# A change to a kernel

A Trainium2 kernel in raw Bass. Each change is traced through the code before it is run; then its result is given, and at the end why.

## The inputs

From the reference program:

~~~python
D_MODEL = 1024
BATCH = 1
SEQ = 256
DEPTH = 2
N_MIXERS = 2
N_ATTN_LAYERS = (DEPTH + 1) // 2
N_CONV_LAYERS = DEPTH // 2
N_HEADS = 8
QK_NOPE_DIM = 128
QK_ROPE_DIM = 64
QK_HEAD_DIM = QK_NOPE_DIM + QK_ROPE_DIM
V_HEAD_DIM = 128
Q_LORA_RANK = 768
KV_LORA_RANK = 256
ROPE_THETA = 10000.0
Q_BLOCK = 128
CONV_WIDTH = 31
CONV_DIM = D_MODEL
N_EXPERTS = 16
N_GROUPS = 4
EXPERTS_PER_GROUP = N_EXPERTS // N_GROUPS
TOP_K = 2
EXPERT_FF = 512
NORM_EPS = 1e-6
kernel_name = 'hybrid_mla_conformer_grouped_moe'
~~~

The reference program's inputs, by name, type and shape:

~~~text
x: float32 [1, 256, 1024]
c: float32 [1, 1024]
positions: int32 [1, 256]
ada_w: float32 [2, 1024, 6144]
ada_b: float32 [2, 6144]
norm1_g: float32 [2, 1024]
norm2_g: float32 [2, 1024]
mla_w_dqkv: float32 [1, 1024, 1088]
mla_q_norm_g: float32 [1, 768]
mla_w_uq: float32 [1, 768, 1536]
mla_kv_norm_g: float32 [1, 256]
mla_w_ukv: float32 [1, 256, 2048]
mla_qk_q_g: float32 [1, 192]
mla_qk_k_g: float32 [1, 192]
mla_w_o: float32 [1, 1024, 1024]
conv_pw1_w: float32 [1, 1024, 2048]
conv_pw1_b: float32 [1, 2048]
conv_dw_w: float32 [1, 31, 1024]
conv_dw_b: float32 [1, 1024]
conv_ln_g: float32 [1, 1024]
conv_ln_b: float32 [1, 1024]
conv_pw2_w: float32 [1, 1024, 1024]
conv_pw2_b: float32 [1, 1024]
router_w: float32 [1024, 16]
router_bias: float32 [16]
moe_w_gate: float32 [2, 16, 1024, 512]
moe_w_up: float32 [2, 16, 1024, 512]
moe_w_down: float32 [2, 16, 512, 1024]
~~~

## The kernel

This version passes the check below. Parts that the changes do not touch are left out, as marked.

~~~python
from contextlib import ExitStack
import concourse.bass as bass
from concourse import mybir
P = 128
D = 1024
T = 256
KD = D // P
NT = T // P
HEADS = 8
PAIRS = HEADS // 2
NOPE = 128
ROPE = 64
QK = NOPE + ROPE
VD = 128
QR = 768
KVR = 256
KQ = QR // P
KKV = KVR // P
TAPS = 31
PADL = TAPS - 1
E = 16
# ... lines 22 to 31 left out
PIECE = 2048
PBUF = 3
MAXB = E + 3
NTAB = 2 * MAXB + 2
# ... lines 36 to 48 left out
for _name, _n in (("ident", P), ("ones", P), ("before", P), ("causal", 3 * P), ("rot", P), ("iota", SLOTS),
# ... lines 50 to 55 left out
ACT = mybir.ActivationFunctionType
AX = mybir.AxisListType.X
F32 = mybir.dt.float32
I32 = mybir.dt.int32
F32R = mybir.dt.float32r
TWO_PI = 6.283185307179586
PI_A = 6.28125
PI_B = 0.0019350051879882812
PI_C = TWO_PI - PI_A - PI_B
MAGIC = 12582912.0
POOL_ADA = [4, 6, 8, 10, 12, 14, 16, 18, 19, 20, 22]
DVE_ADA = [a for a in range(24) if a not in POOL_ADA]
ADA_GROUPS = ((0, 4), (4, 12), (12, 19), (19, 24))
ADA_ORDER = (0, 1, 2, 3, 5, 4, 7, 6, 9, 8, 11, 10, 13, 12, 15, 14, 17, 16, 18, 19, 20, 21, 22, 23)
ADA_MIXER1 = 19
def pieces_of(u):
    return 3 if u == ("dqkv", 1) else 2
# ... lines 73 to 80 stand in the diff
    return first, second
def build(nc, xT, vec, con, rbias, pos, ada_w, w_dqkv, w_uq, w_ukv, w_o, pw1, pw2, w_gate, w_up, w_down, out):
    ctx = ExitStack()
    with ctx:
        def sb(name, shape, dt=F32):
            return ctx.enter_context(nc.sbuf_tensor(name, shape, dt))
        def sem(name):
            return ctx.enter_context(nc.semaphore(name))
        PS = ctx.enter_context(nc.psum_tensor("ps", [P, 8, 512], F32))
        ring = [sb(f"ring{s}", [P, SLOT_F]) for s in range(RING)]
        piece_hi = [sb(f"piece_hi{s}", [P, PIECE], F32R) for s in range(PBUF)]
        piece_lo = [sb(f"piece_lo{s}", [P, PIECE], F32R) for s in range(PBUF)]
        RX = sb("acts_split", [P, 2 * KD * T], F32R)
        XT = sb("XT", [P, KD, T])
        hT = sb("hT", [P, KD, T])
        V = sb("vecs", [P, NVEC])
        C = sb("consts", [P, NCON])
# ... lines 98 to 101 left out
        rstd = sb("rstd", [P, 512])
        root = sb("root", [P, 512])
        eps = sb("eps", [P, 2])
        tab = sb("block_table", [1, 2, NTAB], I32)
# ... lines 106 to 123 left out
        latT = view(3072, 9, T)
# ... lines 125 to 140 left out
        small = view(5120, 2048)
# ... lines 142 to 157 left out
        def ada_acc(a):
            if a in POOL_ADA:
                return pool_acc[:, POOL_ADA.index(a) % 2, :]
            b = DVE_ADA.index(a) % 2
# ... lines 162 to 166 left out
        ident, ones = con_("ident"), con_("ones")
# ... lines 168 to 175 left out
        ada_summed, ada_pooled = sems("ada_summed ada_pooled")
        silu_c, ada_done, ada_stored, mods_ready = sems("silu_c ada_done ada_stored mods_ready")
        dve_seq, pool_seq, eps_ready = sems("dve_seq pool_seq eps_ready")
        resid = sem("residual_updated")
        norm_sq, norm_sum, norm_root, norm_scaled, h_ready, xh_ready, xl_ready = sems(
            "norm_sq norm_sum norm_root norm_scaled h_ready xh_ready xl_ready")
        angles, tables = sems("rope_angles rope_tables")
        item_done, item_stored = sems("item_done item_stored")
        lat_sum, lat_root, lat_ready, lath_ready, latl_ready = sems("lat_sum lat_root lat_ready lath_ready latl_ready")
# ... lines 185 to 195 left out
        logits_done, scores_ready, picks_ready, counts_done, count_rows, offs_done, slots_ready, rows_done, table_ready = sems(
            "logits_done scores_ready picks_ready counts_done count_rows offs_done slots_ready rows_done table_ready")
# ... lines 198 to 206 left out
        pieces = [[(u, i) for u in units[ph] if u[0] != "ada" for i in range(pieces_of(u))] for ph in (0, 1)]
        def unit_shape(kind, i):
            if kind == "dqkv":
                return (KD, (512, 576)[i])
            return {"ada": (KD, 512), "ukv": (2, 2048), "uq": (KQ, 512), "wo": (KD, 512), "pw1": (KD, 512),
# ... lines 212 to 215 left out
        def unit_source(kind, i):
            if kind == "ada":
                l, j = divmod(i, 12)
                return ada_w[l].rearrange("(k p) n -> p k n", p=P)[:, :, j * 512:(j + 1) * 512]
            w = {"dqkv": w_dqkv, "ukv": w_ukv, "uq": w_uq, "wo": w_o, "pw1": pw1, "pw2": pw2}[kind]
# ... lines 221 to 223 left out
        def piece_cols(kind, i, j):
            if kind == "dqkv" and i == 1:
                return (0, 256), (256, 512), (512, 576)
            return {"ukv": ((0, 1024), (1024, 2048))}.get(kind, ((0, 256), (256, 512)))
# ... lines 228 to 232 left out
        def mixer_piece(mx, n):
            (kind, i), j = pieces[mx][n]
            raw = piece_raw(kind, i, j)
            if raw.shape[2] == ROPE:
                raw = raw.unsqueeze(2).to_broadcast([P, KD, 2, ROPE])
                hi, lo = (x.rearrange("p k (a n) -> p k a n", n=ROPE) for x in piece_bufs(n, KD, P))
            else:
                hi, lo = piece_bufs(n, raw.shape[1], raw.shape[2])
            return raw, hi, lo, (kind, i), j
        def moe_piece(j, i, end=False):
# ... lines 243 to 250 left out
            hi, lo = (x[b // 2][:, at:at + PIECE // 2].rearrange("p (k n) -> p k n", n=512)
                      for x in (piece_hi, piece_lo))
            return raw, hi, lo
# ... lines 254 to 265 left out
        def after(j, n=1):
# ... lines 267 to 274 left out
        def _(sp):
            def wait_consumed(mx, n):
                ph = 2 * mx
                us = units[mx]
                if us[n][0] == "ada" and us[n][1] in POOL_ADA:
                    sp.wait_ge(pool_used[mx], sum(u[0] == "ada" and u[1] in POOL_ADA for u in us[:n + 1]))
                else:
                    sp.wait_ge(raw_used[mx], sum(not (u[0] == "ada" and u[1] in POOL_ADA) for u in us[:n + 1]))
# ... lines 283 to 321 left out
                def step(j, final=False):
                    def expert(j):
                        return sp.value_load(tab[0:1, l, bass.ds(nth(j), 1)] if j[0] is not None else
                                             tab[0:1, l, j[1]:j[1] + 1], min_val=0, max_val=E - 1)
                    if not final:
                        e = expert(after(j))
                    for i in range(3):
                        if (i == 2 and j[0] is None and j[1] == 1) or (i < 2 and final):
                            continue
                        if i == 2:
                            e = expert(j)
                        for half in range(2):
                            sp.wait_ge(lo_ready[2 * l + 1], upto(j, 3 if final else 4 * i + 2 * half + 1))
                            expert_unit(l, e, i, half, 0 if final else i)
# ... lines 336 to 355 left out
        def _(pe):
            mm = nc.tensor.matmul
            tr = nc.tensor.transpose
            def mm3(dst, lhs, rhs, start, stop):
                mm(dst, lhs[0], rhs[0], start=start, stop=False)
                mm(dst, lhs[1], rhs[0], start=False, stop=False)
                return mm(dst, lhs[0], rhs[1], start=False, stop=stop)
            def ada(i):
                a = ADA_ORDER[i]
                if a in POOL_ADA:
                    pe.wait_ge(ada_pooled, POOL_ADA.index(a) + 1)
                else:
                    pe.wait_ge(ada_summed, DVE_ADA.index(a) + 1)
                group = [g for g, (first, _) in enumerate(ADA_GROUPS) if first == i]
                if group and group[0]:
                    pe.wait_ge(ada_stored, group[0])
                for m in range(4):
                    ins = mm(PS[:, 7, 4 * a + m:4 * a + m + 1], ada_acc(a)[:, m * P:(m + 1) * P], ones[:, 0:1],
                             start=True, stop=True)
                ins.then_inc(ada_done, 1)
            def norm_sums(n):
                for i in range(4):
                    pe.wait_ge(norm_sq, 4 * n + i + 1)
                    for k in (2 * i, 2 * i + 1):
                        ins = mm(PS[:, 4, 0:T], ones, norm_squares(n)[:, k, :], start=(k == 0), stop=(k == KD - 1))
# ... lines 381 to 390 left out
            def lat():
                for n in range(5):
                    hi, lo = piece_bufs(n, KD, 256 if n < 4 else P)
# ... lines 394 to 398 left out
                    for m in range(2 if n < 4 else 1):
                        for k in range(KD):
# ... lines 401 to 403 left out
                            if n < 4:
                                ins = mm3(PS[:, b, m * T:(m + 1) * T],
                                          (hi[:, k, m * P:(m + 1) * P], lo[:, k, m * P:(m + 1) * P]), x,
                                          k == 0, k == KD - 1)
                            else:
                                ins = mm3(PS[:, 4, 0:T], (hi[:, k, :], lo[:, k, :]), x, k == 0, k == KD - 1)
# ... lines 410 to 413 left out
                for m in range(KQ):
                    mm(PS[:, 5, 0:T], ones, sq[:, m, :], start=(m == 0), stop=(m == KQ - 1))
                for m in range(KKV):
                    ins = mm(PS[:, 5, T:2 * T], ones, sq[:, KQ + m, :], start=(m == 0), stop=(m == KKV - 1))
                ins.then_inc(lat_sum, 1)
                pe.wait_ge(kpe_scaled, 1)
                mm(PS[:, 6, 0:T], con_("rot"), ropetmp[:, 1, :], start=True, stop=True).then_inc(kpe_rot, 1)
            def kv_piece(half):
                n = 5 + half
                _, hi, lo, _, _ = mixer_piece(0, n)
                piece_in(0, n)
                if half == 0:
                    pe.wait_ge(latl_ready, 1)
                lat = lambda k, c: (xh[:, KQ + k, c], xl[:, KQ + k, c])
                for pair in range(2):
                    b = item_bank()
                    for a in range(2):
                        c = 256 * (2 * pair + a)
                        for k in range(KKV):
                            ins = mm3(PS[:, b, a * T:(a + 1) * T], (hi[:, k, c:c + NOPE], lo[:, k, c:c + NOPE]),
                                      lat(k, slice(0, T)), k == 0, k == KKV - 1)
                    ins.then_inc(item_done, 1)
                for t in range(NT):
                    b = item_bank()
                    for k in range(KKV):
                        w = [x[:, k, :].rearrange("p (h c) -> p h c", c=256)[:, :, NOPE:] for x in (hi, lo)]
# ... lines 440 to 444 left out
            def q_piece(i):
                n = 7 + i
                _, hi, lo, _, _ = mixer_piece(0, n)
                piece_in(0, n)
                if i == 0:
                    pe.wait_ge(latl_ready, 4)
                b = item_bank()
                for a in range(2):
                    for k in range(KQ):
                        ins = mm3(PS[:, b, a * T:(a + 1) * T], (hi[:, k, a * P:(a + 1) * P], lo[:, k, a * P:(a + 1) * P]),
# ... lines 455 to 458 left out
            def k_stats():
                pe.wait_ge(item_stored, 13)
                pe.wait_ge(krope_ready, 1)
                for h in range(HEADS):
                    mm(PS[0:HEADS, 5, 0:T], con_("hsel", HEADS, HEADS * h), sq[:, h, :], start=(h == 0), stop=False)
                mm(PS[0:HEADS, 5, 0:T], con_("kpesel", HEADS), kpe_sq, start=False, stop=True).then_inc(k_sum, 1)
            def k_broadcast():
                pe.wait_ge(k_recip, 1)
                for i in range(PAIRS):
                    if i >= 2:
                        pe.wait_ge(bc_used, i - 1)
                    for a in range(2):
                        row = con_("ident", 1, 2 * i + a, HEADS).to_broadcast([HEADS, P])
                        ins = mm(PS[:, 5 + i % 2, a * T:(a + 1) * T], row, rstd[0:HEADS, 0:T], start=True, stop=True)
                    ins.then_inc(bc_done, 1)
            def q_stats():
                pe.wait_ge(item_stored, 19)
                pe.wait_ge(bc_used, PAIRS)
                for h in range(HEADS):
                    mm(PS[0:HEADS, 5, 0:T], con_("hsel", HEADS, HEADS * h), sq[:, h, :], start=(h == 0), stop=False)
                for g in range(PAIRS):
                    ins = mm(PS[0:HEADS, 5, 0:T], con_("psel", HEADS, HEADS * g), sq_rope[:, g, :], start=False,
                             stop=(g == PAIRS - 1))
                ins.then_inc(q_sum, 1)
                for i in range(2):
                    for a in range(2):
                        ins = mm(PS[:, i, a * T:(a + 1) * T], con_("rot"), qr[:, 2 * i + a, :], start=True, stop=True)
                    ins.then_inc(q_rot, 1)
                pe.wait_ge(q_recip, 1)
                for t in range(NT):
                    ins = tr(PS[:, 6, t * HEADS:(t + 1) * HEADS], rstd[0:HEADS, t * P:(t + 1) * P],
                             C[0:HEADS, CC["ident"]:CC["ident"] + HEADS])
                ins.then_inc(q_turned, 1)
            def attn_scores(h):
# ... lines 493 to 499 left out
                for qb, at, n in ((0, 0, P), (1, P, 2 * P)):
                    q = slice(qb * P, (qb + 1) * P)
                    mm(b[:, at:at + n], qn[:, h, q], kn[:, h, 0:n], start=True, stop=False)
                    ins = mm(b[:, at:at + n], qr[r, g, q], kr[r, g, 0:n], start=False, stop=True)
                ins.then_inc(s_done, 1)
            def attn_values(h):
                pe.wait_ge(p_ready, h + 1)
                if h >= 2:
                    pe.wait_ge(pt_stored, h - 1)
                for i in range(3):
                    ins = tr(PS[:, 2 + h % 2, i * P:(i + 1) * P], attn_p[:, h % 2, i * P:(i + 1) * P], ident)
                ins.then_inc(pt_done, 1)
                pe.wait_ge(pt_stored, h + 1)
                if h >= 2:
                    pe.wait_ge(ol_ready, h - 1)
                else:
                    pe.wait_ge(rq_ready, 1)
                pt = attn_pt[:, h % 2, :]
                b = PS[:, 5 + h % 2, :]
                mm(b[:, 0:T], vt[:, 0, h * VD:(h + 1) * VD], pt[:, 0:T], start=True, stop=False)
                mm(b[:, P:T], vt[:, 1, h * VD:(h + 1) * VD], pt[:, T:T + P], start=False,
# ... lines 521 to 527 stand in the diff
                    for m in range(2):
                        for k in range(KD):
                            if i == 0 and m == 0:
                                free(k)
                            ins = mm3(PS[:, i, m * T:(m + 1) * T],
                                      (hi[:, k, m * P:(m + 1) * P], lo[:, k, m * P:(m + 1) * P]),
                                      (xh[:, k, :], xl[:, k, :]), k == 0, k == KD - 1)
                    ins.then_inc(proj_done[mx], 1)
                    pe.wait_ge(proj_done[mx], i + 1)
                    pe.sem_inc(piece_used[2 * mx], 1)
            def mixer0():
                pe.wait_ge(con_in, 16)
                pe.wait_ge(vec_in, 16)
                norm_sums(0)
                for a in range(4):
                    ada(a)
                lat()
                kv_piece(0)
                ada(4)
                kv_piece(1)
                ada(5)
                k_stats()
                for i in range(6):
# ... lines 551 to 553 left out
                    if i:
                        ada(5 + i)
                q_stats()
                for h in range(HEADS):
# ... lines 558 to 560 left out
                    if h in (2, 5):
                        ada(11 + h // 3)
                attn_values(HEADS - 1)
                ada(13)
                project(0, 13, lambda k: pe.wait_ge(ol_ready, k + 1))
            def conv(c):
# ... lines 567 to 571 left out
                for j in range(PE_TAPS):
                    ins = mm(PS[:, CONV_BANKS[c // 2], at:at + T], diag[:, c % 2, j, :], upad[:, c, j:j + T], start=(j == 0),
                             stop=(j == PE_TAPS - 1))
                ins.then_inc(conv_pe, 1)
            def mixer1():
                norm_sums(2)
                for n in range(8):
                    i, half = divmod(n, 2)
                    _, hi, lo, _, _ = mixer_piece(1, n)
# ... lines 581 to 584 left out
                    for m in range(2):
                        for k in range(KD):
                            if n == 0 and m == 0:
                                pe.wait_ge(xl_ready, 4 + k // 2 + 1)
                            ins = mm3(PS[:, b, m * T:(m + 1) * T],
                                      (hi[:, k, m * P:(m + 1) * P], lo[:, k, m * P:(m + 1) * P]),
# ... lines 591 to 594 left out
                    if half and i in (1, 2):
                        conv(2 * i - 2)
                        conv(2 * i - 1)
                        if i == 2:
                            ada(19)
                conv(4)
                conv(5)
                ada(20)
                conv(6)
                conv(7)
                for k in range(KD):
                    pe.wait_ge(conv_ready, max(k // 2, 1) + 1)
                    ins = mm(PS[:, 6, 0:T], ones, cacc[:, k, :], start=(k == 0), stop=(k == KD - 1))
                ins.then_inc(ln_sum, 1)
                for k in range(KD):
                    pe.wait_ge(ln_sq, k // 2 + 1)
                    ins = mm(PS[:, 5, 0:T], ones, sq[:, k, :], start=(k == 0), stop=(k == KD - 1))
                ins.then_inc(ln_var, 1)
                for i in (21, 22, 23):
                    ada(i)
# ... lines 615 to 625 stand in the diff
                            pe.wait_ge(h_ready, 8 * n + k + 1)
                        ins = mm(PS[:, 0, t * E:(t + 1) * E], hT[:, k, t * P:(t + 1) * P],
                                 vcol("router_w", k * E, E), start=(k == 0), stop=(k == KD - 1))
                ins.then_inc(logits_done, 1)
                for i in range(4):
                    t, half = divmod(i, 2)
                    for j in range(4):
                        ins = tr(PS[:, HTOK_BANKS[i], j * P:(j + 1) * P],
                                 hT[:, half * 4 + j, t * P:(t + 1) * P], ident)
                    ins.then_inc(htok_done, 1)
                pe.wait_ge(picks_ready, l + 1)
                picks = [small[:, 256 + t * E:256 + (t + 1) * E] for t in range(NT)]
                b = PS[:, 1, :]
                mm(b[:, 0:E], con_("before"), picks[0], start=True, stop=True)
                mm(b[:, E:2 * E], con_("before"), picks[1], start=True, stop=False)
                mm(b[:, E:2 * E], ones, picks[0], start=False, stop=True)
# ... lines 642 to 656 stand in the diff
                    if k == 0:
# ... lines 658 to 663 stand in the diff
                        ins = mm(PS[:, banks[k % 4], :], htokl[:, t, c], perm[:, t, :], start=False,
                                 stop=(t == NT - 1))
                    ins.then_inc(gather_done, 1)
                pe.wait_ge(gather_stored, 8 * l + KD)
                pe.wait_ge(table_ready, l + 1)
                inner = inner_blocks(pe, l)
                def y_turn(j):
                    pe.wait_ge(y_stored[l], nth(j, 2))
                    for half in range(2):
                        for i in range(4):
                            ins = tr(PS[:, 5 + half, i * P:(i + 1) * P], yb[:, (4 * half + i) * P:(4 * half + i + 1) * P],
                                     ident)
                        ins.then_inc(ytt_done[l], 1)
                def gate_up(j, first, second=False):
                    pe.wait_ge(hcl_ready[l], nth(j))
                    if not first:
                        pe.wait_ge(silu_done[l], nth(j, 1, -1))
                    for i in range(8):
                        u, q = divmod(i, 4)
                        if i == 1 and not first:
                            act_turn(after(j, -1))
                        if i == 6 and not (first or second):
                            y_turn(after(j, -2))
                        _, hi, lo = moe_piece(j, i)
                        pe.wait_ge(lo_ready[ph], upto(j, i))
                        for k in range(2):
                            kk = 2 * q + k
                            ins = mm3(PS[:, u, :], (hch[:, kk, :], hcl[:, kk, :]), (hi[:, k, :], lo[:, k, :]),
# ... lines 692 to 698 left out
                def down(j, of, end=False):
                    for i in range(4):
                        half, q = divmod(i, 2)
                        p = i if end else i + 8
                        _, hi, lo = moe_piece(j, p, end)
# ... lines 704 to 706 left out
                        for k in (2 * q, 2 * q + 1):
                            ins = mm3(PS[:, 3 + half, :], (aTh[:, k, :], aTl[:, k, :]), (hi[:, k % 2, :], lo[:, k % 2, :]),
# ... lines 709 to 741 left out
                for k in range(KD):
                    for s in range(SB):
                        ins = mm(PS[:, k // 2, (k % 2) * T:(k % 2 + 1) * T], ysl[:, s, k * P:(k + 1) * P],
# ... lines 745 to 752 left out
        def _(act_e):
# ... lines 754 to 757 left out
            def norm(n):
                if n == 2:
                    for i in range(PBUF):
                        hi(1, i)
# ... lines 762 to 768 left out
                A(root[:, 0:T], PS[:, 4, 0:T], ACT.Sqrt, bias=eps[:, 0:1], scale=1.0 / D).then_inc(norm_root, 1)
                if n == 0:
                    hi(0, 0)
                    hi(0, 1)
# ... lines 773 to 788 left out
            def hi(mx, n):
                raw, h, _, u, _ = mixer_piece(mx, n)
                wait_unit(act_e, mx, u)
                if n >= PBUF:
                    act_e.wait_ge(piece_used[2 * mx], n - PBUF + 1)
                elif mx:
                    act_e.wait_ge(piece_used[1], upto((inner_blocks(act_e, 0), 4), 3))
                A(h, raw, ACT.Copy).then_inc(hi_ready[2 * mx], 1)
            def root_of(dst, src, n):
                return A(dst, src, ACT.Sqrt, bias=eps[0:dst.shape[0], 0:1], scale=1.0 / n)
# ... lines 799 to 812 left out
            def store_lat(n):
                act_e.wait_ge(item_done, n + 1)
                if n < 4:
                    A(latT[:, 2 * n:2 * n + 2, :], two(n), ACT.Copy)
                    A(sq[:, 2 * n:2 * n + 2, :], two(n), ACT.Square).then_inc(item_stored, 1)
                else:
                    A(latT[:, 8, :], PS[:, 4, 0:T], ACT.Copy)
# ... lines 820 to 829 left out
                A(vt[:, t, half * 512:(half + 1) * 512], PS[:, n % 4, :], ACT.Copy).then_inc(item_stored, 1)
            def store_q(i):
                n = 13 + i
                act_e.wait_ge(item_done, n + 1)
                if i == 0:
                    act_e.wait_ge(k_sum, 1)
                g = i % 4
                dst, s, gain = ((qn[:, 2 * g:2 * g + 2, :], sq[:, 2 * g:2 * g + 2, :], "gq_nope") if i < 4 else
                                (qr[:, 2 * g:2 * g + 2, :], sq_rope[:, 2 * g:2 * g + 2, :], "gq_rope"))
                A(dst, two(n % 4), ACT.Identity, scale=vcol(gain))
                A(s, two(n % 4), ACT.Square).then_inc(item_stored, 1)
            def mixer0():
                norm(0)
                hi(0, 2)
                for n in range(5):
                    store_lat(n)
# ... lines 846 to 853 stand in the diff
                for i in (3, 0, 1, 2):
                    act_e.wait_ge(lat_ready, {3: 1, 0: 2, 1: 3, 2: 4}[i])
                    A(xh[:, 2 * i:2 * i + 2, :], latT[:, 2 * i:2 * i + 2, :], ACT.Copy).then_inc(lath_ready, 1)
                hi(0, 7)
                n = 5
                for half in range(2):
                    for pair in range(2):
                        store_k(n, 2 * half + pair)
                        n += 1
                    for t in range(NT):
                        store_v(n, t, half)
                        n += 1
                    if half == 0:
                        hi(0, 8)
                act_e.wait_ge(k_sum, 1)
                root_of(root[0:HEADS, 0:T], PS[0:HEADS, 5, 0:T], QK).then_inc(k_root, 1)
                hi(0, 9)
                for i in range(6):
                    if i < 3:
                        hi(0, 10 + i)
                    store_q(i)
                act_e.wait_ge(q_sum, 1)
                act_e.wait_ge(k_recip, 1)
                root_of(root[0:HEADS, 0:T], PS[0:HEADS, 5, 0:T], QK).then_inc(q_root, 1)
                for h in range(HEADS):
                    act_e.wait_ge(s_max, h + 1)
                    if h >= 2:
                        act_e.wait_ge(pt_done, h - 1)
                    sm = attn_sm[:, h % 2, :]
                    for i, (at, n) in enumerate(((0, P), (P, 2 * P))):
                        A(attn_p[:, h % 2, at:at + n], attn_s[:, h % 2, at:at + n], ACT.Exp,
                          bias=sm[:, 2 + i:3 + i], accum_out=sm[:, 4 + i:5 + i]).then_inc(p_exp, 1)
                    act_e.wait_ge(pt_done, h + 1)
                    if h >= 2:
                        act_e.wait_ge(o_done, h - 1)
# ... lines 889 to 896 stand in the diff
                for i in range(4):
                    if i:
                        for n in (2 * i + 2, 2 * i + 3):
                            if n < 8:
                                hi(1, n)
                    act_e.wait_ge(glu_done, 2 * i + 2)
                    for a in range(2):
                        c = 2 * i + a
                        if c >= 4:
                            act_e.wait_ge(glu_ready, c - 3)
                        A(sig[:, c % 4, :], PS[:, (2 * i + 1) % 4, a * T:(a + 1) * T], ACT.Sigmoid,
                          bias=vcol("pw1_b", KD + c)).then_inc(glu_sig, 1)
                for n in range(8, 11):
                    hi(1, n)
                act_e.wait_ge(ln_sum, 1)
                A(rstd[:, T:2 * T], PS[:, 6, 0:T], ACT.Copy, scale=1.0 / D).then_inc(ln_mean, 1)
# ... lines 913 to 916 left out
                A(root[:, 0:T], PS[:, 5, 0:T], ACT.Sqrt, bias=eps[:, 0:1], scale=1.0 / D).then_inc(ln_root, 1)
# ... lines 918 to 923 left out
                hi(1, 11)
            def moe(l):
# ... lines 926 to 930 left out
                A(small[:, 0:2 * E], PS[:, 0, 0:2 * E], ACT.Sigmoid).then_inc(scores_ready, 1)
# ... lines 932 to 964 left out
                def step(j, second=False, last=False):
                    hi_m(l, j, 4)
                    hi_m(l, j, 5)
                    act_high(after(j, -1))
                    hi_m(l, j, 6)
                    hi_m(l, j, 7)
                    if not second:
                        act_e.wait_ge(act_ready[l], nth(j, 1, -1))
                    silu(j)
                    hi_m(l, j, 8)
                    hi_m(l, j, 9)
                    if not second:
                        y_out(after(j, -2))
                    hi_m(l, j, 10)
                    hi_m(l, j, 11)
                    if not last:
                        act_e.wait_ge(piece_used[ph], upto(j, 7))
                        slot_in(after(j))
                    ahead(j, 0, last)
                    y_store(after(j, -1), 0, upto(j, 9))
                    ahead(j, 2, last)
                    y_store(after(j, -1), 1, upto(j, 11))
# ... lines 987 to 1018 left out
        def _(pool):
# ... lines 1020 to 1022 left out
            def step(ins):
                seq[0] += 1
                ins.then_inc(pool_seq, 1)
                pool.wait_ge(pool_seq, seq[0])
            def ada(mx, a):
                wait_unit(pool, mx, ("ada", a))
                n = POOL_ADA.index(a)
                if n >= 2:
                    pool.wait_ge(ada_done, ADA_ORDER.index(POOL_ADA[n - 2]) + 1)
                w = unit_ap("ada", a)
                acc, tmp = ada_acc(a), pool_acc[:, 2, :]
                step(nc.gpsimd.tensor_scalar(acc, w[:, 0, :], sc[:, 0:1], 1.0, ALU.mult, ALU.mult))
                for k in range(1, KD):
                    step(nc.gpsimd.tensor_scalar(tmp, w[:, k, :], sc[:, k:k + 1], 1.0, ALU.mult, ALU.mult))
                    if k < KD - 1:
                        step(nc.gpsimd.tensor_tensor(acc, acc, tmp, ALU.add))
                nc.gpsimd.tensor_tensor(acc, acc, tmp, ALU.add).then_inc(ada_pooled, 1)
                pool.wait_ge(ada_pooled, n + 1)
                pool.sem_inc(pool_used[mx], 1)
            pool.wait_ge(silu_c, 1)
            for a in POOL_ADA:
                if a < ADA_MIXER1:
                    ada(0, a)
            pool.wait_ge(con_in, 16)
            pool.wait_ge(resid, 2 * KD)
            for c in range(KD):
# ... lines 1049 to 1054 left out
                if c in (1, 3, 5):
                    ada(1, (19, 20, 22)[c // 2])
        @block.vector
        def _(dve):
# ... lines 1059 to 1063 left out
            def step(ins):
                tick(ins)
                dve.wait_ge(dve_seq, seq[0])
            def bc(ap, shape):
                return ap.to_broadcast(shape)
            def ada_sum(mx, a):
                wait_unit(dve, mx, ("ada", a))
                if a == 0:
                    dve.wait_ge(silu_c, 1)
                n = DVE_ADA.index(a)
                if n >= 2 and a != 5:
                    dve.wait_ge(ada_done, ADA_ORDER.index(DVE_ADA[n - 2]) + 1)
                w, acc = unit_ap("ada", a), ada_acc(a)
                step(v.tensor_scalar(acc, w[:, 0, :], sc[:, 0:1], None, ALU.mult))
                for k in range(1, KD):
                    ins = v.scalar_tensor_tensor(out=acc, in0=w[:, k, :], scalar=sc[:, k:k + 1], in1=acc,
                                                 op0=ALU.mult, op1=ALU.add)
                    if k < KD - 1:
                        step(ins)
                ins.then_inc(ada_summed, 1)
                dve.wait_ge(ada_summed, n + 1)
                dve.sem_inc(raw_used[mx], 1)
            def ada_store(g):
                a, b = ADA_GROUPS[g]
                dve.wait_ge(ada_done, b)
                v.tensor_tensor(mods[:].rearrange("p l c -> p (l c)")[:, 4 * a:4 * b], PS[:, 7, 4 * a:4 * b],
                                vcol("ada_b", 4 * a, 4 * (b - a)), ALU.add).then_inc(ada_stored, 1)
                dve.wait_ge(ada_stored, g + 1)
            def mods_for(n):
                l, w = divmod(n, 2)
                v.scalar_tensor_tensor(out=gsc[:, n, :], in0=mods[:, l, 24 * w + 8:24 * w + 16], scalar=1.0,
                                       in1=vcol(("norm1", "norm2")[w], KD * l, KD), op0=ALU.add,
                                       op1=ALU.mult).then_inc(mods_ready, 1)
# ... lines 1097 to 1102 stand in the diff
                                    ALU.mult).then_inc(norm_scaled, 1)
            def split_x(src, his, base, signal, order=(0, 1, 2, 3)):
                for n, i in enumerate(order):
                    dve.wait_ge(his, base + n + 1)
                    ks = slice(2 * i, 2 * i + 2)
                    v.tensor_tensor(xl[:, ks, :], src[:, ks, :], xh[:, ks, :].bitcast(F32),
                                    ALU.subtract).then_inc(signal, 1)
            def lo(mx, n):
                raw, h, l_, u, j = mixer_piece(mx, n)
                dve.wait_ge(hi_ready[2 * mx], n + 1)
                v.tensor_tensor(l_, raw, h.bitcast(F32), ALU.subtract).then_inc(lo_ready[2 * mx], 1)
                if j == pieces_of(u) - 1:
                    dve.wait_ge(lo_ready[2 * mx], n + 1)
                    dve.sem_inc(raw_used[mx], 1)
            def residual(bank, k, gate):
                at = (k % 2) * T
                return v.scalar_tensor_tensor(out=XT[:, k, :], in0=PS[:, bank, at:at + T], scalar=gate,
                                              in1=XT[:, k, :], op0=ALU.mult, op1=ALU.add)
            def rope_tables():
                dve.wait_ge(pos_in, 16)
                dve.wait_ge(vec_in, 16)
                ang, n = ropetmp[:, 0, :], ropetmp[:, 1, :]
                step(v.tensor_copy(sin_t, posi))
                step(v.tensor_scalar(ang, sin_t, vcol("inv_freq"), None, ALU.mult))
                step(v.tensor_scalar(n, ang, 1.0 / TWO_PI, MAGIC, ALU.mult, ALU.add))
                step(v.tensor_scalar(n, n, MAGIC, None, ALU.subtract))
                for part in (PI_A, PI_B, PI_C):
                    step(v.scalar_tensor_tensor(out=ang, in0=n, scalar=-part, in1=ang, op0=ALU.mult, op1=ALU.add))
                step(v.tensor_scalar(ang, ang, 3.1415925, -3.1415925, ALU.min, ALU.max))
                v.tensor_copy(sin_t, ang).then_inc(angles, 1)
                step(v.tensor_scalar(n, ang, -1.0, None, ALU.mult))
                v.tensor_tensor(cos_t, ang, n, ALU.max).then_inc(angles, 1)
            def latents():
                dve.wait_ge(item_stored, 5)
# ... lines 1137 to 1152 stand in the diff
                step(v.tensor_tensor(ropetmp[:, 0, :], ropetmp[:, 1, :], cos_t, ALU.mult))
                v.tensor_tensor(krope, krope, ropetmp[:, 0, :], ALU.add).then_inc(krope_ready, 1)
            def scale_keys():
                dve.wait_ge(krope_ready, 1)
                for i in range(PAIRS):
                    dve.wait_ge(bc_done, i + 1)
                    b = PS[:, 5 + i % 2, :].rearrange("p (a t) -> p a t", t=T)
                    ks = kn[:, 2 * i:2 * i + 2, :]
                    v.tensor_tensor(ks, ks, b, ALU.mult)
                    for a in range(2):
                        r = slice(ROPE * a, ROPE * a + ROPE)
                        ins = v.tensor_tensor(kr[r, i, :], krope[r, :], b[r, a, :], ALU.mult)
                    ins.then_inc(bc_used, 1)
            def queries():
                dve.wait_ge(q_root, 1)
                v.reciprocal(rstd[0:HEADS, 0:T], root[0:HEADS, 0:T]).then_inc(q_recip, 1)
# ... lines 1169 to 1191 left out
            def normalise(h):
                sm = attn_sm[:, h % 2, :]
                dve.wait_ge(p_exp, 2 * h + 2)
                step(v.reciprocal(sm[:, 6:8], sm[:, 4:6]))
                p = attn_p[:, h % 2, :]
                v.tensor_scalar(p[:, 0:P], p[:, 0:P], sm[:, 6:7], None, ALU.mult)
                v.tensor_scalar(p[:, P:3 * P], p[:, P:3 * P], sm[:, 7:8], None, ALU.mult).then_inc(p_ready, 1)
            def o_low(h):
                dve.wait_ge(oh_ready, h + 1)
                v.tensor_tensor(xl[:, h, :], PS[:, 5 + h % 2, 0:T], xh[:, h, :].bitcast(F32),
                                ALU.subtract).then_inc(ol_ready, 1)
            def mixer0():
                ada_sum(0, 0)
                ada_sum(0, 1)
                norm(0)
                ada_sum(0, 2)
                ada_sum(0, 3)
                ada_store(0)
                mods_for(0)
                lo(0, 0)
                split_x(hT, xh_ready, 0, xl_ready)
                dve.wait_ge(con_in, 16)
# ... lines 1214 to 1221 stand in the diff
                for n in range(7, 9):
                    lo(0, n)
                dve.wait_ge(k_root, 1)
                dve.wait_ge(lat_ready, 4)
                v.reciprocal(rstd[0:HEADS, 0:T], root[0:HEADS, 0:T]).then_inc(k_recip, 1)
                scale_keys()
                for n in range(9, 11):
                    lo(0, n)
                ada_sum(0, 9)
                for n in range(11, 13):
                    lo(0, n)
                ada_sum(0, 11)
                dve.wait_ge(bc_used, PAIRS)
                queries()
                for h in range(HEADS):
                    softmax(h)
# ... lines 1238 to 1258 stand in the diff
                    a = c % 2
                    dve.wait_ge(glu_sig, c + 1)
                    v.scalar_tensor_tensor(out=upad[:, c, PADL:], in0=PS[:, (2 * i) % 4, a * T:(a + 1) * T],
                                           scalar=vcol("pw1_b", c), in1=sig[:, c % 4, :], op0=ALU.add,
                                           op1=ALU.mult).then_inc(glu_ready, 1)
                dve.wait_ge(glu_ready, cs[1] + 1)
                for c in cs:
                    j = PE_TAPS
                    tick(v.tensor_scalar(cacc[:, c, :], upad[:, c, j:j + T], vcol("dw_w", c * TAPS + j),
                                         vcol("dw_b", c), ALU.mult, ALU.add))
                for j in range(PE_TAPS + 1, TAPS):
                    for c in cs:
                        dve.wait_ge(dve_seq, seq[0] - 1)
                        tick(v.scalar_tensor_tensor(out=cacc[:, c, :], in0=upad[:, c, j:j + T],
                                                    scalar=vcol("dw_w", c * TAPS + j), in1=cacc[:, c, :],
                                                    op0=ALU.mult, op1=ALU.add))
# ... lines 1275 to 1281 left out
            def mixer1():
                for n in range(PBUF):
                    lo(1, n)
# ... lines 1285 to 1291 left out
                split_x(hT, xh_ready, 4, xl_ready)
                lo(1, 3)
                for i in range(4):
                    if i in (1, 2):
                        lo(1, 2 * i + 2)
                        lo(1, 2 * i + 3)
                    if i == 3:
                        ada_sum(1, 21)
# ... lines 1300 to 1302 left out
                ada_sum(1, 23)
                conv_finish(3)
                for n in range(8, 11):
                    lo(1, n)
                step(v.tensor_tensor(gate_bias, mods[:, 1, 16:24], vcol("pw2_b", 0, KD), ALU.mult))
                dve.wait_ge(ln_mean, 1)
                for i in range(4):
                    ks = slice(2 * i, 2 * i + 2)
                    v.tensor_tensor(cacc[:, ks, :], cacc[:, ks, :], bc(rstd[:, T:2 * T].unsqueeze(1), [P, 2, T]),
# ... lines 1312 to 1315 left out
                step(v.reciprocal(rstd[:, 0:T], root[:, 0:T]))
                for i in range(4):
                    ks = slice(2 * i, 2 * i + 2)
                    v.tensor_tensor(cacc[:, ks, :], cacc[:, ks, :], bc(rstd[:, 0:T].unsqueeze(1), [P, 2, T]),
                                    ALU.mult).then_inc(ln_scaled, 1)
                split_x(cacc, xh_ready, 8, xl_ready)
                lo(1, 11)
# ... lines 1323 to 1332 left out
            def route(l):
                def buf(at, *shape):
# ... lines 1335 to 1337 left out
                    b = small[:, at:at + n]
# ... lines 1339 to 1359 left out
                gt = small[:, 768:768 + G8 * 16].rearrange("p (g i j) -> p g i j", i=PER, j=PER)
                et = small[:, 896:896 + G8 * 16].rearrange("p (g i j) -> p g i j", i=PER, j=PER)
# ... lines 1362 to 1385 left out
                step(v.reciprocal(ws, ws))
                step(v.tensor_tensor(w, w, bc(ws.unsqueeze(2), [P, NT, E]), ALU.mult))
                dve.wait_ge(counts_done, l + 1)
                c16, n16 = small[0:E, 512:512 + P], small[0:E, 640:641]
# ... lines 1390 to 1407 left out
                off, beg, end = small[0:E, 660:661], small[0:E, 661:662], small[0:E, 662:663]
                v.tensor_copy(small[0:E, 660:662], PS[0:E, 2, 64:66])
# ... lines 1410 to 1412 left out
                b0 = small[0:E, 672:672 + MAXB + 1]
                t0 = small[0:E, 704:704 + MAXB + 1]
                tb = small[0:E, 1024:1024 + NTAB]
# ... lines 1416 to 1423 left out
                v.tensor_scalar(tb[:, 0:1], n16, 3.0 / E, None, ALU.subtract).then_inc(slots_ready, 1)
                dve.wait_ge(rows_done, l + 1)
                v.tensor_copy(tab[0:1, l, :], PS[0:1, 3, 0:NTAB]).then_inc(table_ready, 1)
# ... lines 1427 to 1431 left out
                for t in range(NT):
                    wp = wperm[:, t, :]
                    step(v.tensor_scalar(wp, iota, sa[:, t:t + 1], wa[:, t:t + 1], ALU.is_equal, ALU.mult))
                    tmp = rstd if t == 0 else root
# ... lines 1436 to 1513 left out
def kernel(**inputs):
# ... lines 1515 to 1551 left out
    con = np.concatenate([
        np.eye(P), np.ones((P, P)), i[:, None] < i[None, :],
# ... lines 1554 to 1557 left out
    uq = f["mla_w_uq"][0].reshape(QR, HEADS, QK)
    arrays = {
# ... lines 1560 to 1566 left out
        "w_uq": np.concatenate([uq[:, :, :NOPE].reshape(QR, -1), uq[:, :, NOPE:].reshape(QR, -1)], axis=1),
# ... lines 1568 to 1586 left out
~~~

## The check

Each version is built for the chip and then run in the instruction-level simulator with its race detector on. The run must end, and the outputs must be finite and agree with the reference within bounds. A version can fail by a data race, a semaphore race, a deadlock, NaN or inf, wrong values, a read of memory that it has not written, or a refusal by the build. The simulator fills memory that was never written with NaN and refuses most reads of bytes that still belong to an earlier tile. The race detector takes semaphore waits and drains, with what follows from them, as order. Queue order serves between TensorE's matmuls and transposes, except in the row-tile case below; on another engine it does not order a compute instruction's write after an earlier compute instruction's read, whatever the distance. It also counts as data races, when nothing orders them, two engines on one PSUM bank and 32-partition quadrant, reads included; two matmuls from different row tiles of one tiling mode into one bank and quadrant; and two Pool instructions in which different Q7 cores both read or both write the same 16 partitions, the cores being counted from each operand's start partition. A wait on an engine's compute instruction covers its earlier compute instructions. Most reads of SBUF or PSUM bytes last written under another tensor's name are refused, padding included.

## Change 1, to the kernel above

~~~diff
--- before.py
+++ after.py
@@ -73,8 +73,8 @@
 def unit_plan():
     def ada(*a):
         return [("ada", i) for i in a]
-    first = ada(0, 1, 2, 3) + [("dqkv", 0)] + ada(4, 5) + [("dqkv", 1), ("ukv", 0)] + ada(6, 7) + [("uq", 0)]
-    first += ada(8) + [("uq", 1)] + ada(9) + [("uq", 2)] + ada(10, 11, 12, 13) + [("wo", 0)] + ada(14, 15)
+    first = ada(0, 1, 2, 3) + [("dqkv", 0), ("dqkv", 1)] + ada(4, 5) + [("ukv", 0)] + ada(6, 7) + [("uq", 0)]
+    first += ada(8) + [("uq", 1)] + ada(9) + [("uq", 2)] + ada(10, 11) + [("wo", 0)] + ada(12, 13, 14, 15)
     first += [("wo", 1)] + ada(16, 17, 18)
     second = [("pw1", 0), ("pw1", 1)] + ada(19) + [("pw1", 2)] + ada(20) + [("pw1", 3)] + ada(21, 22, 23)
     second += [("pw2", 0), ("pw2", 1)]
@@ -521,7 +521,7 @@
                    stop=True).then_inc(o_done, 1)
             def project(mx, first, free):
                 for i in range(4):
-                    if mx == 0 and i:
+                    if mx == 0 and i in (1, 2):
                         ada(13 + i)
                     _, hi, lo, _, _ = mixer_piece(mx, first + i)
                     piece_in(2 * mx, first + i)
@@ -615,11 +615,10 @@
                 project(1, 8, lambda k: pe.wait_ge(xl_ready, 8 + k // 2 + 1))
             def moe(l):
                 ph, n = 2 * l + 1, 2 * l + 1
-                if l == 0:
-                    ada(17)
                 norm_sums(n)
                 if l == 0:
-                    ada(18)
+                    ada(16)
+                    ada(17)
                 for t in range(NT):
                     for k in range(KD):
                         if t == 0:
@@ -642,15 +641,14 @@
                 for t in range(NT):
                     ins = mm(b[0:E, 64:64 + P], picks[t], ones, start=(t == 0), stop=(t == NT - 1))
                 ins.then_inc(counts_done, 1)
+                if l == 0:
+                    ada(18)
                 pe.wait_ge(count_rows, l + 1)
                 c16, n16 = small[0:E, 512:512 + P], small[0:E, 640:641]
                 b = PS[:, 2, :]
                 mm(b[:, 0:E], c16, con_("tri16", E, 0, E), start=True, stop=True)
                 mm(b[0:E, 64:65], con_("tri16", E, 0, E), c16[:, 0:1], start=True, stop=True)
                 mm(b[0:E, 65:66], con_("tri16", E, 0, E), n16, start=True, stop=True).then_inc(offs_done, 1)
-                pe.wait_ge(slots_ready, l + 1)
-                mm(PS[0:1, 3, 0:NTAB], ones[0:E, 0:1], small[0:E, 1024:1024 + NTAB], start=True,
-                   stop=True).then_inc(rows_done, 1)
                 pe.wait_ge(htokl_ready, 4 * l + 4)
                 banks = (5, 6, 4, 0)
                 for k in range(KD):
@@ -658,6 +656,10 @@
                         pe.wait_ge(perm_ready, 2 * l + NT)
                     if k >= 4:
                         pe.wait_ge(gather_stored, 8 * l + k - 3)
+                    if k == 4:
+                        pe.wait_ge(slots_ready, l + 1)
+                        mm(PS[0:1, 3, 0:NTAB], ones[0:E, 0:1], small[0:E, 1024:1024 + NTAB], start=True,
+                           stop=True).then_inc(rows_done, 1)
                     c = slice(k * P, (k + 1) * P)
                     for t in range(NT):
                         mm(PS[:, banks[k % 4], :], htokh[:, t, c], perm[:, t, :], start=(t == 0), stop=False)
@@ -846,8 +848,8 @@
                     if n < 4:
                         hi(0, n + 3)
                 act_e.wait_ge(lat_sum, 1)
+                root_of(root[:, T:2 * T], PS[:, 5, T:2 * T], KVR).then_inc(lat_root, 1)
                 root_of(root[:, 0:T], PS[:, 5, 0:T], QR).then_inc(lat_root, 1)
-                root_of(root[:, T:2 * T], PS[:, 5, T:2 * T], KVR).then_inc(lat_root, 1)
                 act_e.wait_ge(angles, 2)
                 A(sin_t, sin_t, ACT.Sin).then_inc(tables, 1)
                 A(cos_t, cos_t, ACT.Sin, bias=eps[:, 1:2], scale=-1.0).then_inc(tables, 1)
@@ -889,8 +891,12 @@
                     A(attn_pt[:, h % 2, :], PS[:, 2 + h % 2, 0:3 * P], ACT.Copy).then_inc(pt_stored, 1)
                     act_e.wait_ge(o_done, h + 1)
                     A(xh[:, h, :], PS[:, 5 + h % 2, 0:T], ACT.Copy).then_inc(oh_ready, 1)
-                for n in range(13, 17):
-                    hi(0, n)
+                    if h == 0:
+                        hi(0, 13)
+                        hi(0, 14)
+                    if h == 6:
+                        hi(0, 15)
+                hi(0, 16)
             def mixer1():
                 norm(2)
                 hi(1, 3)
@@ -1097,6 +1103,8 @@
             def norm(n):
                 dve.wait_ge(norm_root, n + 1)
                 step(v.reciprocal(rstd[:, 0:T], root[:, 0:T]))
+                if n == 1:
+                    dve.wait_ge(ada_done, ADA_ORDER.index(17) + 1)
                 for i in range(4):
                     ks = slice(2 * i, 2 * i + 2)
                     v.tensor_tensor(hT[:, ks, :], XT[:, ks, :], bc(rstd[:, 0:T].unsqueeze(1), [P, 2, T]),
@@ -1137,16 +1145,21 @@
                 dve.wait_ge(angles, 2)
                 v.tensor_scalar(ropetmp[:, 1, :], latT[:, 8, :], vcol("gk_rope"), None,
                                 ALU.mult).then_inc(kpe_scaled, 1)
-                dve.wait_ge(lat_root, 2)
-                step(v.reciprocal(rstd[:], root[:]))
+                dve.wait_ge(lat_root, 1)
+                step(v.reciprocal(rstd[:, T:2 * T], root[:, T:2 * T]))
                 for m in (6, 7, 0, 1, 2, 3, 4, 5):
+                    if m == 0:
+                        dve.wait_ge(lat_root, 2)
+                        step(v.reciprocal(rstd[:, 0:T], root[:, 0:T]))
                     g = vcol("q_norm", m) if m < KQ else vcol("kv_norm", m - KQ)
                     r = rstd[:, 0:T] if m < KQ else rstd[:, T:2 * T]
                     ins = v.scalar_tensor_tensor(out=latT[:, m, :], in0=latT[:, m, :], scalar=g, in1=r, op0=ALU.mult,
                                                  op1=ALU.mult)
                     if m % 2:
                         ins.then_inc(lat_ready, 1)
-                split_x(latT, lath_ready, 0, latl_ready, (3, 0, 1, 2))
+                    if m == 1:
+                        split_x(latT, lath_ready, 0, latl_ready, (3,))
+                split_x(latT, lath_ready, 1, latl_ready, (0, 1, 2))
                 dve.wait_ge(tables, 2)
                 dve.wait_ge(kpe_rot, 1)
                 step(v.tensor_tensor(krope, PS[:, 6, 0:T], sin_t, ALU.mult))
@@ -1214,8 +1227,10 @@
                 dve.wait_ge(rb_in, 16)
                 lo(0, 1)
                 rope_tables()
+                for n in range(2, 5):
+                    lo(0, n)
                 ada_sum(0, 5)
-                for n in range(2, 7):
+                for n in range(5, 7):
                     lo(0, n)
                 latents()
                 ada_sum(0, 7)
@@ -1238,21 +1253,24 @@
                     if h:
                         o_low(h - 1)
                     normalise(h)
+                    if h == 1:
+                        lo(0, 13)
+                        lo(0, 14)
                     if h == 3:
                         ada_sum(0, 13)
                     if h == 4:
                         ada_store(1)
                         mods_for(1)
+                    if h == 6:
+                        ada_sum(0, 15)
                 o_low(HEADS - 1)
-                for n in range(13, 15):
-                    lo(0, n)
-                ada_sum(0, 15)
-                for n in range(15, 17):
-                    lo(0, n)
-                ada_sum(0, 17)
+                lo(0, 15)
+                lo(0, 16)
                 for k in range(KD):
                     dve.wait_ge(proj_done[0], k // 2 + 1)
                     residual(k // 2, k, mods[:, 0, 16 + k:17 + k]).then_inc(resid, 1)
+                    if k == 1:
+                        ada_sum(0, 17)
             def conv_pair(i):
                 cs = (2 * i, 2 * i + 1)
                 for c in cs:
~~~

### Trace

1. The hunks in order.
- `unit_plan`: `("dqkv", 1)` now precedes ada 4 and 5, and `("wo", 0)` precedes ada 12 and 13. The phase keeps 27 units.
- PE `project`: ada(14) and ada(15) only.
- PE `moe`: ada(16) and ada(17) follow `norm_sums`, and ada(18) follows `counts_done`. All use PSUM bank 7.
- PE: the rows matmul into bank 3 moves to gather step k == 4.
- ACT: the KV root comes first.
- ACT: hi 13 and 14 at h == 0, hi 15 at h == 6, hi 16 after the heads.
- DVE `norm(1)`: a new wait on `ada_done`.
- DVE `latents`: the reciprocal is split, and `split_x` is split into (3,) and (0, 1, 2).
- DVE `mixer0`: lo 2-4 before ada 5, lo 13 and 14 at h == 1, ada 15 at h == 6, lo 15 and 16 after the heads, ada 17 after residual k == 1.

2. Does DVE consumption still match the unit order that `raw_used` counts? The non-Pool units are now 0, 1, 2, 3, dqkv0, dqkv1, 5, ukv0, 7, uq0, uq1, 9, uq2, 11, wo0, 13, 15, wo1, 17. DVE runs ada 0-3, lo 0-1, lo 2-4, ada 5, lo 5-6, ada 7, lo 7-8, lo 9-10, ada 9, lo 11-12, ada 11, lo 13-14, ada 13, ada 15, lo 15-16, ada 17. The sequences are equal, and Pool's order stays ascending.

3. Does PE still run ada(0) to ada(18) once each? The calls are 0-3, 4, 5, 6-10, 11 at h = 2, 12 at h = 5, 13, then 14 and 15 in `project`, 16 and 17, then 18. None is skipped. `ADA_ORDER` gives a = 15 for ada(14), 14 for ada(15), 17 for ada(16), 16 for ada(17).

4. Accumulator reuse. ada_sum(15) has n = 9 and waits for a = 11, so `ada_done` >= 11, reached before attention. ada_sum(17) has n = 10 and waits for a = 13, so `ada_done` >= 13, reached at PE h == 5. Pool a = 16 waits for 14 (ada(13)), and Pool a = 18 waits for 16 (ada(15)). None of these waits depends on the moved calls.

5. Does ada(16) after `norm_sums` leave its accumulator exposed to `norm(1)`? The new wait is `ADA_ORDER.index(17) + 1` = 17, exactly ada(16)'s completion. PE reaches ada(16) after `norm_sums(1)`, which does not need DVE's `hT` writes, so no cycle forms. The accumulator addresses are left out. If they lie in `hT`, the wait closes that overlap.

6. Pieces with PBUF = 3. hi(0,13) waits `piece_used` >= 11, hi(0,14) waits 12 and hi(0,15) waits 13; pieces 0 to 12 are spent before attention. hi(0,16) waits 14, which needs piece 13 in `project`. That needs `ol_ready` 8, and `o_low(7)` precedes lo(15) on DVE. Piece 13's low half was written at h == 1. No cycle there. Each lo waits for its hi, so the slot reuse is ordered through ACT.

7. Attention interleaving. ACT finishes head 0, then does hi 13 and 14, then the head 1 exponentials. DVE does `normalise(1)` (`p_exp` >= 4), then lo 13 (`hi_ready` >= 14). ACT's head 1 exponentials do not wait for those lows. At h == 6 ACT waits for wo1, unit 23. With a ring of R slots it needs unit 23 - R consumed. R is left out, but for any R >= 2 that is a = 14 (Pool, needing `ada_done` 12, PE h == 2) or an earlier unit. DVE consumed a = 13 at h == 3. The wait ends.

8. Early part: lo 3 needs hi 3, after `store_lat(0)`; lo 4 needs hi 4, after `store_lat(1)`. PE runs `lat()` before ada(4), so ada 5 being later delays nothing in a circle. `kv_piece(0)` waits for `latl_ready` 1, which follows ada_sum(5) on DVE, and ada(4) follows that on PE.

9. Latents. `lat_root` 1 now means `root[:, T:2*T]`, and DVE reads that half. The other half is read after `lat_root` 2. The order 6, 7, 0, 1 raises `lat_ready` to 1 after m = 7 and 2 after m = 1. ACT copies pair 3 on 1, and DVE's `split_x(..., 0, ..., (3,))` waits `lath_ready` 1. The second call waits 2, 3, 4, matching pairs 0, 1, 2 gated by `lat_ready` 2, 3, 4. DVE still has two more multiplies per later pair to issue before it waits on them. The DVE read of its own `latT` is ordered through ACT. The later write of `rstd[0:HEADS, 0:T]` has `dve.wait_ge(lat_ready, 4)`.

10. Residuals: after k == 1, ada_sum(17) waits only on `ada_done` 13 and the unit load. With lo 16 already done, its slot cannot depend on later DVE work. PE's projection passes i = 2 and 3 do not wait for residuals.

11. ada(18) after `counts_done`: the group check for i = 18 finds no first member. It waits `ada_pooled` 8, supplied by Pool a = 18. Would `ada_store(2)`, needing `ada_done` 19, stand before `route` on DVE? That would close a circle through `picks_ready`. The placement is left out, and its values feed layer 1 modulations. HTOK_BANKS and `pool_acc`'s address are left out too.

12. Rows at k == 4. The previous rows position preceded the gather. DVE does `then_inc(slots_ready, 1)`, `dve.wait_ge(rows_done, l + 1)`, then copies `tab`. PE now first passes `perm_ready` 2l + 2 at k == 0 and `gather_stored` 8l + 1 at k == 4. If `perm` were written after the `tab` copy, or if DVE drained gather 0, DVE and PE would wait on each other. The lines that raise both semaphores are left out. After the `tab` copy the printed loop builds `wperm`, the weighted form, which the gather does not read. No printed line puts `perm` after it, so no circle is shown.

13. Bank 3 itself: the gather banks are 5, 6, 4, 0, so the rows share none of them. PE waits `table_ready` before the blocks, so `down` cannot write bank 3 under DVE's `tab` read. `small[0:E, 1024:...]` is held because DVE stops at `rows_done`. The operands are unchanged, hence still legal.

14. Ranking. No printed line yields a fault. The riskiest change is the moved rows matmul, with a possible deadlock in omitted lines. Its data side is closed by `pe.wait_ge(slots_ready, l + 1)` and `pe.wait_ge(table_ready, l + 1)`. The riskiest new access is the late PE read of accumulator 17, closed by the new `ada_done` 17 wait. The forecast is a pass, with deadlock as the main alternative.

Verdict before the run: it passes the check (chance of passing: 71 in 100).

### Result

The version passed the check.

## Why change 1 passed

A near version failed with a data race:

~~~text
RaceCondition: Single-core race (core 0)
WRITE(hT) without proper synchronization with prior op READ(hT) which is PE instruction #893, but this WRITE is only synchronized with PE instructions through #892.
Prior Instruction I-1626 :  PE Matmult wait:S[ada_summed]>=11 out=[dt.float32@ps_set+3652:[[4096, 128], [1, 1]]] in=[dt.float32@consts_set+128:[[1568, 128], [1, 1]], dt.float32@hT_set:[[2048, 128], [1, 128]]] start_tensor_calc=True stop_tensor_calc=True tile_size=(128, 128) tile_position=(0, 0) 
[cut]
~~~

From that version to this one:

~~~diff
--- before.py
+++ after.py
@@ -1104,4 +1104,6 @@
                 dve.wait_ge(norm_root, n + 1)
                 step(v.reciprocal(rstd[:, 0:T], root[:, 0:T]))
+                if n == 1:
+                    dve.wait_ge(ada_done, ADA_ORDER.index(17) + 1)
                 for i in range(4):
                     ks = slice(2 * i, 2 * i + 2)
~~~

The easiest place to break is the accumulator of a = 17. `ada_acc(17)` takes `b = DVE_ADA.index(a) % 2` = 10 % 2 = 0, and the message shows that the buffer lies in `hT`.

The old code called ada(16) in `project` at i = 3, ahead of `norm_sums(1)`. `dve.wait_ge(norm_root, n + 1)` therefore covered it, because the square root follows PE's sums and a wait covers PE's earlier instructions. The change calls ada(16) after `norm_sums(n)`, so `norm_root` stops short of it while `norm(1)` overwrites `hT`.

The near version differs only by the missing wait, and its message fits. The prior op waits `ada_summed>=11`, which is `DVE_ADA.index(17) + 1`. It writes `ps` offset 3652 = 7·512 + 4·17, and it reads `hT` from its start. It is PE #893, while the write was ordered only through #892, likely the last matmul of `norm_sums(1)`.

The added `dve.wait_ge(ada_done, ADA_ORDER.index(17) + 1)` waits for 17. That value comes from the last of ada(16)'s four matmuls, so all four reads precede the write. The rule, a wait on an engine's compute instruction covers its earlier compute instructions but not later ones, comes from the stated check and the message.

The trace in hindsight. Step 5 decided it: it named ada(16) after `norm_sums`, the possible overlap with `hT`, and the wait for 17 with no cycle. Steps 5, 7, 11 and 12 rested in part on left-out lines: the accumulator address, the ring size, the place of `ada_store(2)`, and where `perm_ready` and `gather_stored` are raised. The near version's message settles the address: the accumulator is in `hT`. The pass settles for the simulator that neither the late ada(18) nor the rows matmul at k == 4 closes a circle or races. A chip was not run.

To carry over. When a matmul that reads a buffer moves behind the instruction whose completion used to release that buffer, check that the engine overwriting it is now ordered after the moved read, for instance by a wait on that read's own last increment or on a later compute instruction of the reading engine, and that this read does not itself need the overwrite.
